# A change to a kernel

A Trainium2 kernel in Tile. Each change is traced through the code before it is run; then its result is given, and at the end why.

## The inputs

From the reference program:

~~~python
D_MODEL = 1024
BATCH = 1
SEQ = 1024
DEPTH = 2
N_MIXERS = 2
HEAD_DIM_A = 64
DIL_GROUPS = ((128, 1), (512, 4), (2048, 16))
HEADS_PER_GROUP_A = 6
N_HEADS_A = HEADS_PER_GROUP_A * len(DIL_GROUPS)
WIDTH_A = N_HEADS_A * HEAD_DIM_A
N_BUCKETS = 32
T5_MAX_DISTANCE = 1024
N_HEADS_B = 16
QK_NOPE_DIM = 64
QK_ROPE_DIM = 32
V_HEAD_DIM = 64
Q_LORA_RANK = 256
KV_LORA_RANK = 128
WIDTH_B = N_HEADS_B * V_HEAD_DIM
IN_B = Q_LORA_RANK + KV_LORA_RANK + QK_ROPE_DIM + WIDTH_B
ROPE_THETA = 10000.0
Q_BLOCK = 128
DEPTH_A = (DEPTH + N_MIXERS - 1) // N_MIXERS
DEPTH_B = DEPTH // N_MIXERS
DEEPNORM_ALPHA = (2.0 * DEPTH) ** 0.25
DEEPNORM_BETA = (8.0 * DEPTH) ** -0.25
LN_EPS = 1e-5
RMS_EPS = 1e-6
NEG_INF = -1e30
DA_HEADS = 4
DA_QK_DIM = 64
DA_V_DIM = 2 * DA_QK_DIM
DA_ROT_DIM = DA_QK_DIM // 4
ROPE_THETA_2 = 500000.0
RET_HEADS = 4
RET_QK_DIM = 32
RET_V_DIM = 2 * RET_QK_DIM
RET_THETA = 10000.0
RET_CHUNK = 128
POOL_GROUPS = 4
POOL_DIM = 64
IN_WIDTH = 2560
D_FF = 2816
def setup_inputs(seed=0):
    out = dict(first_inputs(seed))
    for name, value in second_inputs(seed + 1).items():
        if name != "x":
            out[name + "_2"] = value
    return out
def setup_inputs(seed=0):
    import zlib
    import numpy as np
    out = dict(_drawn_inputs(seed))
    spreads = {}
    factors = {'rel_bias': 8.0, 'ada_b': 8.0, 'b_q_norm': 8.0, 'b_w_uq': 7.866, 'b_kv_norm': 8.0}
    for name, (base, spread) in spreads.items():
        noise = np.random.default_rng([zlib.crc32(name.encode()), seed]).standard_normal(out[name].shape)
        drawn = base * np.exp(spread * noise) if base else spread * noise
        out[name] = __import__('jax').numpy.asarray(drawn.astype(out[name].dtype))
    for name, factor in factors.items():
        out[name] = (out[name] * factor).astype(out[name].dtype)
    return out
~~~

## The kernel

This version passes the check below. Parts that the changes do not touch are left out, as marked.

~~~python
# ... lines 1 to 3 stand in the diff
import concourse.bass as bass
import concourse.bacc as bacc
import concourse.tile as tile
from concourse import bass_utils, mybir
from concourse.masks import make_identity
F32 = mybir.dt.float32
F32R = mybir.dt.float32r
I32 = mybir.dt.int32
AF = mybir.ActivationFunctionType
OP = mybir.AluOpType
AX = mybir.AxisListType
PSUM = bass.MemoryType.PSUM
DRAM = bass.MemoryType.DRAM
P = 128
S = 1024
D = 1024
NT = 8
KT = 8
NEG = -1e30
WA = 1152
DILS = (1, 4, 16)
ALPHA = 4.0 ** 0.25
HB = 16
IN_B = 1440
DFF = 2816
NCT = DFF // P
def host_constants():
# ... lines 31 to 33 left out
    for g, dil in enumerate(DILS):
        for i in range(512):
            off = i - 255
            if abs(off) > 64:
                oh[32, g, i] = 1.0
                continue
            rel = off * dil
# ... lines 41 to 76 left out
    cm = np.where(idx[None, :] <= idx[:, None], 0.0, NEG).astype(f)
# ... lines 78 to 85 left out
class UT:
    def __init__(self, k, name):
        self.hi = [k.ut.tile([P, 4, KT, P], F32R, tag=f"uh{h}", name=f"uh{h}_{name}") for h in range(2)]
        self.lo = [k.ut.tile([P, 4, KT, P], F32R, tag=f"ul{h}", name=f"ul{h}_{name}") for h in range(2)]
    def rhs(self, part, half, kt):
        return (self.hi if part == 0 else self.lo)[half][:, :, kt, :]
    def lhs(self, part, t, kt):
        return (self.hi if part == 0 else self.lo)[t // 4][:, t % 4, kt, :]
class Pools:
    def __init__(self, rest, tags):
        self.rest, self.tags = rest, tags
    def tile(self, shape, dtype, **kw):
        return self.tags.get(kw.get("tag"), self.rest).tile(shape, dtype, **kw)
class TagPool:
    def __init__(self, k, ctx, name, bufs, side):
        self.k, self.ctx, self.name, self.bufs, self.side, self.pools = k, ctx, name, bufs, side, {}
    def reserve(self, *tags):
        for t in tags:
            self.pools[t] = self.k.pool(self.ctx, f"{self.name}_{t}", bufs=self.bufs, side=self.side)
    def tile(self, shape, dtype, **kw):
        t = kw.get("tag") or kw["name"]
        if t.startswith("dconst"):
            return self.pools["dconst"].tile(shape, dtype, **kw)
        if t not in self.pools:
            self.reserve(t)
        return self.pools[t].tile(shape, dtype, **kw)
PASSES = ((1, 0), (0, 0), (0, 1))
class Kern:
    def __init__(self, nc, tc, ins, out):
        self.nc, self.tc, self.i, self.out = nc, tc, ins, out
        self.n = 0
        self.ready = {}
        self.pin = False
        self.ps = Pools(None, {})
    def mm(self, *args, **kw):
        ins = self.nc.tensor.matmul(*args, **kw)
        if self.pin:
            self.tc.keep_in_program_order(ins)
    def tr(self, *args):
        ins = self.nc.tensor.transpose(*args)
        if self.pin:
            self.tc.keep_in_program_order(ins)
    def nm(self, s):
        self.n += 1
        return f"{s}_{self.n}"
    def pool(self, ctx, name, bufs=1, space=None, side="left"):
        kw = {} if space is None else {"space": space}
        if space != DRAM:
            kw["side"] = side
        return ctx.enter_context(self.tc.tile_pool(name=self.nm(name), bufs=bufs, **kw))
    def tags(self, ctx, name, bufs=1, side="left"):
# ... lines 137 to 141 left out
    def pp(self, tag, bufs, shape=None):
        return self.ps.tile(shape or [P, 512], F32, tag=tag, bufs=bufs, name=self.nm(tag))
    def raw(self, shape=None):
        return self.wr.tile(shape or [P, 1024], F32, tag="wr", bufs=5, name=self.nm("wr"))
    def split(self, hi, lo, src, scale=None):
        nc = self.nc
        if scale is None:
            nc.scalar.copy(hi, src)
            nc.vector.tensor_tensor(lo, src, hi.bitcast(F32), OP.subtract)
        else:
            nc.scalar.mul(hi, src, scale)
            nc.vector.scalar_tensor_tensor(lo, src, scale, hi.bitcast(F32), OP.mult, OP.subtract)
    def wsplit(self, hi, lo, raw, eng=None, cut=1):
        self.nc.vector.tensor_copy(hi, raw)
        n = hi.shape[-1] // cut
        for c in range(cut):
            cs = slice(c * n, (c + 1) * n)
            (eng or self.nc.gpsimd).tensor_tensor(lo[..., cs], raw[..., cs], hi[..., cs].bitcast(F32), OP.subtract)
    def bcast_load(self, dst, row):
        self.nc.sync.dma_start(dst, row.partition_broadcast(P))
    def load_w(self, pool, w, c0, n, kts=KT, tag="w", bufs=None, dve=0, cut=1):
        nc = self.nc
        step = min(kts, max(1, 1024 // n))
        res = []
        kw = {} if bufs is None else {"bufs": bufs}
        for k0 in range(0, kts, step):
            m = min(step, kts - k0)
            r = self.raw([P, step, n])
            nc.sync.dma_start(r[:, :m], w[k0 * P:(k0 + m) * P, c0:c0 + n].rearrange("(k p) n -> p k n", p=P))
            hi = pool.tile([P, step, n], F32R, tag=tag + "h", name=self.nm(tag + "h"), **kw)
            lo = pool.tile([P, step, n], F32R, tag=tag + "l", name=self.nm(tag + "l"), **kw)
            eng = nc.vector if dve and (k0 // step) % dve == 0 else nc.gpsimd
            self.wsplit(hi[:, :m], lo[:, :m], r[:, :m], eng, cut)
            res += [(hi[:, j], lo[:, j]) for j in range(m)]
        return res
# ... lines 177 to 188 stand in the diff
        for kt in range(kts):
            for a, b in PASSES:
                self.mm(ps, lhs(b, kt), w[kt][a][:, cols], start=(m == 0), stop=(m == 3 * kts - 1))
                m += 1
    def transposes(self, dst, src, n):
        for k in range(n):
            self.tr(dst[:, k], src[:, k * P:(k + 1) * P], self.ident)
    def to_T(self, src, ut, t):
        for h in range(2):
            ps = self.pp("t", 2, [P, 4, P])
            self.transposes(ps, src[:, h * 512:(h + 1) * 512], 4)
            ks = slice(h * 4, h * 4 + 4)
            self.split(ut.hi[t // 4][:, t % 4, ks], ut.lo[t // 4][:, t % 4, ks], ps)
    def rsqrt(self, y, v, pool, src=None, mul=1.0, eps=0.0):
        nc = self.nc
        t = pool.tile(list(v.shape), F32, tag="rs", bufs=4, name=self.nm("rs"))
        yi = y.bitcast(I32)
        if src is not None:
            nc.vector.tensor_scalar(v, src, mul, eps, OP.mult, OP.add)
        nc.vector.tensor_scalar(yi, v.bitcast(I32), 1, None, OP.arith_shift_right)
        if v.shape[-1] == 1 and len(v.shape) == 2:
            m = pool.tile(list(v.shape), F32, tag="rs2", bufs=4, name=self.nm("rs"))
            nc.vector.tensor_scalar(m, v, -0.5, None, OP.mult)
            nc.vector.tensor_scalar(yi, yi, -1, 0x5F3759DF, OP.mult, OP.add)
            for _ in range(3):
# ... lines 214 to 217 left out
        for _ in range(3):
# ... lines 219 to 221 left out
    def silu2(self, out, src, tmp):
        self.nc.scalar.activation(tmp, src, AF.Tanh, scale=0.5)
        self.nc.vector.scalar_tensor_tensor(out, tmp, 1.0, src, OP.add, OP.mult)
    def rms_rstd(self, src, n, eps, junk, pool):
        nc = self.nc
        ss = pool.tile([P, 1], F32, tag="ss", bufs=4, name=self.nm("ss"))
        nc.scalar.activation(junk, src, AF.Square, accum_out=ss)
# ... lines 229 to 232 left out
    def setup(self, ctx):
# ... lines 234 to 236 left out
        self.ut = self.pool(ctx, "ut")
        self.dr = self.pool(ctx, "dram", space=DRAM)
        self.ident = self.cp.tile([P, P], F32, name="ident")
        make_identity(nc, self.ident)
        self.xs = [self.dr.tile([S, D], F32, name=f"xs{j}") for j in range(2)]
        self.modd = self.dr.tile([4, 1024], F32, name="modd")
    def transposed_columns(self, dst, rows_ap, nrow, pool):
        nc = self.nc
        t = pool.tile([nrow, P], F32, tag="tc", bufs=2, name=self.nm("tc"))
        nc.sync.dma_start(t, rows_ap)
        ps = self.pp("t", 2)
        self.tr(ps[:, :nrow], t, self.ident[:nrow, :nrow])
        nc.vector.tensor_copy(dst, ps[:, :nrow])
    def phase_A(self, x_in):
        nc, i = self.nc, self.i
        with ExitStack() as ctx:
            self.wp = self.tags(ctx, "wp", bufs=3)
            ut = UT(self, "a")
            cs = self.cp.tile([P, KT], F32, name="cs")
            tvd = self.dr.tile([18, 512], F32, name="tvd")
            tbd = self.dr.tile([18, P, 512], F32, name="tbd")
            with ExitStack() as c0:
                tp = self.tags(c0, "a0", side="right")
                self.psum(c0, "txm")
                c8 = tp.tile([P, KT], F32, name="c8")
# ... lines 262 to 265 left out
                for t in range(NT):
                    xt = tp.tile([P, D], F32, tag="xt", bufs=4, name=self.nm("xt"))
                    nc.scalar.dma_start(xt, x_in[t * P:(t + 1) * P, :])
                    for h in range(2):
                        ps = self.pp("x", 4, [P, 4, P])
                        self.transposes(ps, xt[:, h * 512:(h + 1) * 512], 4)
                        dst = xT[:, h * 4:h * 4 + 4, t * P:(t + 1) * P]
                        if h:
                            nc.scalar.copy(dst, ps)
                        else:
                            nc.vector.tensor_copy(dst, ps)
# ... lines 277 to 281 left out
                cz = tp.tile([P, KT + 1, 256], F32, name="cz")
                nc.gpsimd.memset(cz, 0.0)
                for kt in range(KT + 1):
                    nc.gpsimd.tensor_copy(cz[:, kt, ::17], (cs[:, kt:kt + 1] if kt < KT else self.ones).to_broadcast([P, 16]))
                acc = tp.tile([P, 2, 1024], F32, name="acc")
                mp = self.pp("m", 1, [16, P])
                self.ready[0] = self.load_w(self.wp, i["a_w_in"][0], 0, P)
                def add_rows(j, kt, src, start=False, stop=False):
                    for q in range(8):
                        c = j * 8 + q
                        self.mm(mp, cz[:, kt, c * 16:c * 16 + 16], src[:, q * P:(q + 1) * P],
                                         start=start and c == 0, stop=stop and c == 15)
                KD = 6
                for kt in range(KT):
                    for j in range(2):
# ... lines 297 to 300 left out
                        elif kt == 0:
                            nc.vector.tensor_scalar(acc[:, j], r, cs[:, 0:1], None, OP.mult)
                        else:
                            nc.vector.scalar_tensor_tensor(acc[:, j], r, cs[:, kt:kt + 1], acc[:, j], OP.mult, OP.add)
                for j in range(2):
                    add_rows(j, KT, acc[:, j], stop=True)
                row = tp.tile([16, P], F32, name="row")
                nc.vector.tensor_copy(row, mp)
                mt = self.pp("t", 2)
                self.tr(mt[:, :16], row, self.ident[:16, :16])
                nc.vector.tensor_tensor(mc, mc, mt[:, :16], OP.add)
                for kt in range(KT):
                    xm = tp.tile([P, S], F32, tag="xt", bufs=4, name=self.nm("xm"))
                    nc.vector.tensor_scalar(xm, xT[:, kt], mc[:, 8 + kt:9 + kt], mc[:, kt:kt + 1], OP.mult, OP.add)
                    for h in range(2):
                        hs = slice(h * 512, (h + 1) * 512)
                        nc.scalar.activation(ut.hi[h][:, :, kt], xT[:, kt, hs], AF.Identity,
                                             bias=mc[:, kt:kt + 1], scale=mc[:, 8 + kt:9 + kt])
                        eng = nc.gpsimd if h and kt % 2 else nc.vector
                        eng.tensor_tensor(ut.lo[h][:, :, kt], xm[:, hs].rearrange("p (t n) -> p t n", n=P),
                                          ut.hi[h][:, :, kt].bitcast(F32), OP.subtract)
# ... lines 322 to 324 left out
                nc.vector.memset(rb[32:33, :], NEG)
                nc.scalar.dma_start(rb[:32, :], i["rel_bias"])
                tvs = []
                for g in range(3):
                    ps = self.pp("x", 4)
                    self.mm(ps[:6, :], rb[:, g * 6:(g + 1) * 6], oh[:, g, :], start=True, stop=True)
                    tvs.append(tp.tile([6, 512], F32, tag="tv", bufs=3, name=self.nm("tv")))
                    nc.vector.tensor_copy(tvs[g], ps[:6, :])
                for g in range(3):
                    nc.sync.dma_start(tvd[g * 6:(g + 1) * 6, :], tvs[g])
                    nc.sync.dma_start(tbd[g * 6:(g + 1) * 6],
                                      tvd[g * 6:(g + 1) * 6, None, :].to_broadcast([6, P, 512]))
            self.psum(ctx, "tg")
            c1 = ExitStack()
            self.psum(c1, "", "so")
            ag = self.tags(ctx, "ag")
            lp = Pools(self.tags(c1, "al", side="right"), {t: ag for t in ("sg", "wb", "xs", "o")})
            yT = self.dr.tile([WA, S], F32, name="yTa")
            std = self.dr.tile([3, S, 12], F32, name="std")
            wtd = self.dr.tile([3, 3, 2, S], F32, name="wtd")
# ... lines 345 to 391 stand in the diff
            r = self.raw()
            nc.sync.dma_start(r, i["ada_w"][layer, kt * P:(kt + 1) * P, part * 1024:(part + 1) * 1024])
            if kt == 0:
# ... lines 395 to 400 stand in the diff
            qs = slice(q * 512, (q + 1) * 512)
            ps = self.pp("t", 2)
            self.mm(ps[:1], self.ones, acc[:, qs], start=True, stop=True)
            if part == 1:
                nc.vector.scalar_tensor_tensor(ab[:, qs], ps[:1], 1.0, ab[:, qs], OP.add, OP.add)
            else:
# ... lines 407 to 413 stand in the diff
        def perm(ap):
            return ap.rearrange("p (i d) -> p d i", d=dil)
        def flat(ap):
# ... lines 417 to 496 stand in the diff
                                                   OP.mult, OP.add)
                else:
# ... lines 499 to 550 stand in the diff
        nc.sync.dma_start(st, std[hp].rearrange("(t p) (a g s) -> p t a g s", p=P, a=2, g=3))
        mn = lp.tile([P, NT, 2], F32, tag="st1", bufs=1, name=self.nm("st1"))
        e = lp.tile([P, NT, 2, 3], F32, tag="st2", bufs=1, name=self.nm("st2"))
        z = lp.tile([P, NT, 2, 3], F32, tag="st3", bufs=1, name=self.nm("st3"))
        zz = lp.tile([P, NT, 2], F32, tag="st4", bufs=1, name=self.nm("st4"))
        nc.vector.tensor_reduce(mn, st[:, :, :, :, 0], AX.X, OP.min)
        for g in range(3):
            nc.vector.tensor_tensor(e[:, :, :, g], mn, st[:, :, :, g, 0], OP.subtract)
        nc.scalar.activation(e, e, AF.Exp)
        for g in range(3):
            nc.vector.tensor_tensor(z[:, :, :, g], e[:, :, :, g], st[:, :, :, g, 1], OP.mult)
        nc.vector.tensor_reduce(zz, z, AX.X, OP.add)
        nc.vector.reciprocal(zz, zz)
        for g in range(3):
            nc.vector.tensor_tensor(z[:, :, :, g], e[:, :, :, g], zz, OP.mult)
        for g in range(3):
            for a in range(2):
                nc.sync.dma_start(wtd[hp, g, a, :].rearrange("(t p) -> p t", p=P), z[:, :, a, g])
    def rope_pairs(self, eng, a, b, cos, sin, pool, shp):
# ... lines 570 to 576 left out
    def phase_B(self, ut):
        nc, i = self.nc, self.i
        w_in = i["b_w_in"][0]
        sgd = self.dr.tile([1024, S], F32, name="sgd")
        yT = self.dr.tile([1024, S], F32, name="yTb")
        rd = self.dr.tile([HB, S], F32, name="rdb")
        with ExitStack() as ctx:
            kp = self.tags(ctx, "bk")
            cr = ExitStack()
            rp = self.tags(cr, "bl", side="right")
            lat = [rp.tile([P, 3, S], F32R, name=self.nm("lat")) for _ in range(2)]
            kbuf = [[kp.tile([96, S], F32R, name=self.nm("kb")) for _ in range(2)] for _ in range(4)]
            rope = kp.tile([P, NT, 2, 16], F32, name="rope32")
            nc.sync.dma_start(rope, i["k_rope32"])
            with ExitStack() as c1:
                gp = self.tags(c1, "b1g", bufs=2)
                c0 = ExitStack()
                lp = self.tags(c0, "b1", side="right")
                self.psum(c1, "tn", "g")
# ... lines 596 to 598 left out
                w = self.load_w(lp, w_in, 0, 416, tag="wb", bufs=4)
                for t in range(NT):
                    ps = self.pp("n", 2)
                    self.gemm_N(ps[:, :416], w, slice(0, 416), lambda b, kt: ut.lhs(b, t, kt))
# ... lines 603 to 606 left out
                    for j, (a, n) in enumerate(((0, 256), (256, 128))):
                        nc.scalar.activation(junk[:, :n], ps[:, a:a + n], AF.Square, accum_out=ss[:, j:j + 1])
                        nc.vector.tensor_scalar(ss[:, j:j + 1], ss[:, j:j + 1], 1.0 / n, 1e-6, OP.mult, OP.add)
                    self.rsqrt(rr, ss, lp)
                    for j, (a, n) in enumerate(((0, 256), (256, 128))):
                        nc.vector.scalar_tensor_tensor(c[:, a:a + n], ps[:, a:a + n], rr[:, j:j + 1], gq[:, a:a + n],
                                                       OP.mult, OP.mult)
                    nc.scalar.copy(c[:, 384:416], ps[:, 384:416])
# ... lines 615 to 618 left out
                    self.tr(tp[:32, 3, :], c[:, 384:416], self.ident)
                    ts = slice(t * P, (t + 1) * P)
                    self.split(lat[0][:, :, ts], lat[1][:, :, ts], tp[:, :3])
                    self.split(kbuf[0][0][64:96, ts], kbuf[0][1][64:96, ts], tp[:32, 3])
                c0.close()
                for j in range(8):
                    ps = [self.pp("g", 4) for _ in range(2)]
                    self.gemm_T(self.load_w(gp, w_in, 416 + j * P, P), ut, ps)
                    sg = gp.tile([P, S], F32, tag="sg", bufs=1, name=self.nm("sg"))
                    for h in range(2):
                        th = gp.tile([P, 512], F32, tag="th", bufs=2, name=self.nm("th"))
# ... lines 630 to 635 left out
            parts = [(list(range(a, b)), yb[a:b]) for a, b in ((0, 4), (4, 6), (6, 7), (7, 8))]
            ct = ExitStack()
# ... lines 638 to 640 left out
            with ExitStack() as c2:
                tail = self.mla_heads(c2, cr, lat, kbuf, rope, sgd, yT, rd, begin_tail)
        return self.tail_finish(ct, tail, parts[1:], i["b_w_out"][0], self.xs[0], 1)
    def mla_heads(self, ctx, cr, lat, kbuf, rope, sgd, yT, rd, begin_tail):
        nc, i = self.nc, self.i
        lp = self.tags(ctx, "b2")
# ... lines 647 to 651 left out
        def quad_w(qd):
# ... lines 653 to 659 left out
            vt = self.ut.tile([P, NT, 4, P], F32R, tag=("uh1", "ul1")[qd % 2], name=self.nm("v"))
            quad[qd] = (qr, wv, vt, wq)
        def quad_q(qd, t, ps):
            qr, _, _, wq = quad[qd]
# ... lines 664 to 668 left out
        def quad_v(qd, t, ps):
            _, wv, vt, _ = quad[qd]
# ... lines 671 to 674 left out
        def pair_k(qd, pr, half):
            wv = quad[qd][1]
            hs = slice(half * 512, (half + 1) * 512)
# ... lines 678 to 680 left out
            for a in range(2):
                kb = kbuf[pr * 2 + a]
                self.split(kb[0][0:64, hs], kb[1][0:64, hs], ps[a * 64:(a + 1) * 64])
        def pair_o(j):
            sg = lp.tile([P, S], F32, tag="sgb", bufs=1, name=self.nm("sg"))
            nc.sync.dma_start(sg, sgd[j * P:(j + 1) * P, :])
            pair[j] = (sg, lp.tile([P, S], F32, tag="ob", bufs=2, name=self.nm("o")))
        def head_qT(head, h):
            if h == 0:
                head_q[head] = [lp.tile([96, NT, P], F32R, tag=n, bufs=2, name=self.nm(n)) for n in ("qh", "ql")]
            qh, ql = head_q[head]
# ... lines 692 to 696 left out
        def scores(n):
            head, t = divmod(n, NT)
            if t == 0:
                stats[head] = lp.tile([P, NT], F32, tag="smb", bufs=2, name=self.nm("sm"))
            qh, ql = head_q[head]
            kh, kl = kbuf[head % 4]
            sp = self.pp("s", 2, [P, 1024])
            for half in range(2):
                hs = slice(half * 512, (half + 1) * 512)
                for m, (x, y) in enumerate(((ql, kh), (qh, kh), (qh, kl))):
                    self.mm(sp[:, hs], x[:, t, :], y[:, hs], start=(m == 0), stop=(m == 2))
            nm = lp.tile([P, 1], F32, tag="nmb", bufs=4, name=self.nm("nm"))
            nc.vector.tensor_reduce(nm, sp, AX.X, OP.max, negate=True)
            pe = lp.tile([P, S], F32, tag="pe", bufs=2, name=self.nm("pe"))
            nc.scalar.activation(pe, sp, AF.Exp, bias=nm, accum_out=stats[head][:, t:t + 1])
            probs[n] = pe
        def transpose(n):
            qp = n // 2
            if n % 2 == 0:
                outs[qp] = self.ut.tile([P, 2, KT, 256], F32R, tag=("uh0", "ul0")[qp % 2], name=self.nm("pt"))
            pt, pe = outs[qp], probs.pop(n)
            qs = slice(n % 2 * P, (n % 2 + 1) * P)
            for h in range(2):
                tp = self.pp("t", 2, [P, 4, P])
                self.transposes(tp, pe[:, h * 512:(h + 1) * 512], 4)
                ks = slice(h * 4, h * 4 + 4)
                self.split(pt[:, 0, ks, qs], pt[:, 1, ks, qs], tp)
        def values(qp, part):
            head = qp // 4
            hq, a = head % 4, head % 2
            pt, vt, o = outs[qp], quad[head // 4][2], pair[head // 2][1]
# ... lines 728 to 742 left out
        def finish(head):
            sm = stats.pop(head)
            nc.vector.tensor_scalar(sm, sm, 2.0, None, OP.mult)
            nc.vector.reciprocal(sm, sm)
            nc.sync.dma_start(rd[head].rearrange("(t p) -> p t", p=P), sm)
            if head % 2:
                j = head // 2
                sg, o = pair.pop(j)
                rb = self.raw()
                for b in range(2):
                    nc.sync.dma_start(rb[b * 64:(b + 1) * 64, :], rd[j * 2 + b].partition_broadcast(64))
                nc.gpsimd.tensor_tensor(sg, sg, rb, OP.mult)
                nc.gpsimd.tensor_tensor(o, o, sg, OP.mult)
                nc.sync.dma_start(yT[j * P:(j + 1) * P, :], o)
# ... lines 757 to 764 left out
        self.pin = True
        for n in range(NQ + 4):
            head, t = divmod(n, NT)
# ... lines 768 to 773 left out
            more = head + 2 < HB and qd * 4 + 4 < HB
# ... lines 775 to 794 left out
            if n == NQ - NT - 1:
                tail = begin_tail()
        self.pin = False
# ... lines 798 to 801 left out
        for n, kt in enumerate(kts):
# ... lines 803 to 808 left out
    def tail_begin(self, ctx, parts, w_out, layer, eng):
        pool = self.tags(ctx, "fe", side="right")
        if layer == 0:
            self.psum(ctx, "", "y")
        gate = self.raw()
        self.bcast_load(gate, self.modd[0] if layer == 0 else self.modd[3])
        w = self.tail_weights(pool, w_out, [k for ks, _ in parts for k in ks], gate, eng)
        return pool, gate, w, parts
    def tail_finish(self, ctx, early, late, w_out, x_res, layer):
        nc, i = self.nc, self.i
        ut = UT(self, f"n{layer}")
# ... lines 820 to 895 left out
        w_in = i["w_in_2"][l]
# ... lines 897 to 971 left out
        qk = lp.tile([P, NT, 256], F32, name="rqk")
        sg = lp.tile([P, NT, 256], F32, name="rsg")
# ... lines 974 to 1001 left out
        for half in range(2):
# ... lines 1003 to 1067 left out
        rs = lp.tile([P, NT, 4], F32, name=self.nm("rrs"))
# ... lines 1069 to 1077 left out
    def diff_attention(self, dp, wn, l, ut, w_in, mixd, late_pool, begin_tail, more_tail):
# ... lines 1079 to 1099 left out
        vs = []
# ... lines 1101 to 1108 left out
        lp = late_pool()
# ... lines 1110 to 1121 left out
        def project(n):
            h, t = divmod(n, NT)
            ps = self.pp("g", 2)[:, :256]
            self.gemm_N(ps, wq[h], slice(0, 256), lambda b, kt: ut.lhs(b, t, kt))
            c = dp.tile([P, 6, 64], F32, tag="dc", bufs=3, name=self.nm("dc"))
            nc.scalar.mul(c[:, 0:2].rearrange("p a b -> p (a b)"), ps[:, :P], 0.125)
            nc.scalar.copy(c[:, 2:].rearrange("p (a e) b -> p a e b", a=2),
                           ps[:, P:].rearrange("p (a b) -> p a b", a=2)[:, :, None, :].to_broadcast([P, 2, 2, 64]))
            self.rope_pairs(nc.gpsimd, c[:, :, 0:8], c[:, :, 8:16],
                            rope[:, t, 0, None, :].to_broadcast([P, 6, 8]),
                            rope[:, t, 1, None, :].to_broadcast([P, 6, 8]), dp, [P, 6, 8])
            raw_qk[n] = c
# ... lines 1134 to 1152 left out
        def scores(n, m):
            h, t = divmod(n, NT)
            W = (t + 1) * P
# ... lines 1156 to 1179 left out
        def transpose(n, half):
            t = n % NT
            if half * 4 > t:
                return
            m = min(4, t + 1 - half * 4)
            hi, lo = (lp.tile([P, 4, P], F32R, tag=f"dp{x}{half}", bufs=1, name=self.nm("dp")) for x in "hl")
            tp = self.pp("t", 2, [P, 4, P])
            self.transposes(tp, ex[n][0][0][:, half * 512:], m)
            self.split(hi[:, :m], lo[:, :m], tp[:, :m])
            pt.setdefault(n, []).extend((hi[:, j], lo[:, j]) for j in range(m))
# ... lines 1190 to 1208 left out
        def finish(n):
            h, t = divmod(n, NT)
            if n >= 0 and t % 4 == 3:
                oa, ss = oas.pop(n // 4)
                rr = lp.tile([P, 4], F32, tag="drr", bufs=2, name=self.nm("drr"))
                nc.vector.tensor_scalar(ss, ss, 1.0 / P, 1e-6, OP.mult, OP.add)
                self.rsqrt(rr, ss, lp)
                for j in range(4):
                    nc.vector.scalar_tensor_tensor(oa[:, j], oa[:, j], rr[:, j:j + 1], gs, OP.mult, OP.mult)
                nc.sync.dma_start(mixd[(t - 3) * P:(t + 1) * P, h * P:(h + 1) * P].rearrange("(t p) n -> p t n", p=P), oa)
        NQ = 4 * NT
        load_qk(0)
        self.pin = True
# ... lines 1222 to 1244 left out
        self.pin = False
# ... lines 1246 to 1260 left out
        ut = UT(self, f"m{l}")
        w_early, _, raws, ys = early
# ... lines 1263 to 1325 left out
    def phase_mlp(self, l, ut, x_res, last):
        nc, i = self.nc, self.i
        G = 2
# ... lines 1329 to 1421 left out
        ut, xd = k.phase_A(ins["x"][0])
# ... lines 1423 to 1425 left out
        ut, xd = k.phase_B(ut)
# ... lines 1427 to 1445 left out
    res = bass_utils.run_bass_kernel_spmd(nc, [arrays], core_ids=[0])
    return np.asarray(res.results[0]["out"]).reshape(1, S, D)
~~~

## The check

Each version is built for the chip and then run in the instruction-level simulator with its race detector on. The run must end, and the outputs must be finite and agree with the reference within bounds. A version can fail by a data race, a semaphore race, a deadlock, NaN or inf, wrong values, a read of memory that it has not written, or a refusal by the build. The simulator fills memory that was never written with NaN and refuses most reads of bytes that still belong to an earlier tile. Tile gives a tile its slot at its first write; tiles of one tag take their slots in the order in which the code first writes them, while other ready work may be reordered; a deadlock over slots is found when the kernel is built. The race detector takes semaphore waits and drains, with what follows from them, as order. Queue order serves between TensorE's matmuls and transposes, except in the row-tile case below; on another engine it does not order a compute instruction's write after an earlier compute instruction's read, whatever the distance. It also counts as data races, when nothing orders them, two engines on one PSUM bank and 32-partition quadrant, reads included; two matmuls from different row tiles of one tiling mode into one bank and quadrant; and two Pool instructions in which different Q7 cores both read or both write the same 16 partitions, the cores being counted from each operand's start partition. A wait on an engine's compute instruction covers its earlier compute instructions. Most reads of SBUF or PSUM bytes last written under another tensor's name are refused, padding included.

## Change 1, to the kernel above

~~~diff
--- before.py
+++ after.py
@@ -1,3 +1,4 @@
+import itertools
 import math
 from contextlib import ExitStack, contextmanager
 import numpy as np
@@ -177,12 +178,13 @@
     def gemm_T(self, w, ut, out, cols=slice(0, P)):
         nc = self.nc
         for half in range(2):
-            n = 0
-            for kt in range(KT):
-                for a, b in PASSES:
-                    self.mm(out[half], w[kt][a][:, cols], ut.rhs(b, half, kt),
-                                     start=(n == 0), stop=(n == 3 * KT - 1))
-                    n += 1
+            self.gemm_T_half(w, ut, half, out[half], cols)
+    def gemm_T_half(self, w, ut, half, ps, cols=slice(0, P)):
+        n = 0
+        for kt in range(KT):
+            for a, b in PASSES:
+                self.mm(ps, w[kt][a][:, cols], ut.rhs(b, half, kt), start=(n == 0), stop=(n == 3 * KT - 1))
+                n += 1
     def gemm_N(self, ps, w, cols, lhs, kts=KT):
         nc = self.nc
         m = 0
@@ -345,47 +347,86 @@
             parts = [([3 * g + hp for g in range(3)], yT.rearrange("(g h p) n -> h g p n", g=3, p=P)[hp])
                      for hp in range(3)]
             w_in = i["a_w_in"][0]
-            mod_jobs = [(0, 2), (1, 0), (1, 1), (1, 2)]
-            for hp in range(3):
-                os = []
-                for g in range(3):
-                    os.append(self.dil_group(lp, ut, w_in, hp, g, tbd, std))
-                    if mod_jobs:
-                        self.mod_job(lp, cs, *mod_jobs.pop(0))
-                self.dil_weights(lp, hp, std, wtd)
-                if hp == 1:
-                    self.load_conv(lp)
-                gws = [self.load_w(self.wp, w_in, 3 * WA + g * 384 + hp * P, P) for g in range(3)]
-                if hp == 2:
-                    c1.close()
-                    ct = ExitStack()
-                    tail = self.tail_begin(ct, parts[:2], i["a_w_out"][0], 0, nc.vector)
-                for g in range(3):
-                    c0 = g * 384 + hp * P
-                    ps = [self.pp("g", 2) for _ in range(2)]
-                    self.gemm_T(gws[g], ut, ps)
-                    sg = lp.tile([P, S], F32, tag="sg", bufs=2, name=self.nm("sg"))
-                    for h in range(2):
-                        hs = slice(h * 512, (h + 1) * 512)
-                        th = lp.tile([P, 512], F32, tag="xs", bufs=3, name=self.nm("th"))
-                        self.silu2(sg[:, hs], ps[h], th)
-                    wb = lp.tile([P, S], F32, tag="wb", bufs=1, name=self.nm("wb"))
-                    for a in range(2):
-                        nc.sync.dma_start(wb[a * 64:(a + 1) * 64, :], wtd[hp, g, a, :].partition_broadcast(64))
-                    nc.vector.tensor_tensor(sg, sg, wb, OP.mult)
-                    nc.gpsimd.tensor_tensor(sg, sg, os[g], OP.mult)
-                    nc.sync.dma_start(yT[c0:c0 + P, :], sg)
+            groups = [(hp, g) for hp in range(3) for g in range(3)]
+            qkv = {}
+            fills = {j: self.dil_project(lp, ut, w_in, *groups[j], qkv) for j in range(9)}
+            for _ in fills[0]:
+                pass
+            mods = {0: (0, 2), 1: (1, 0), 2: (1, 1), 4: (1, 2)}
+            conv = self.load_conv(lp)
+            self.pin = True
+            os, pend = {}, []
+            def step(job):
+                if job:
+                    job.scores()
+                if pend:
+                    pend[0].transpose()
+                yield
+                if pend:
+                    pend.pop().values()
+                if job:
+                    pend.append(job)
+            for j, (hp, g) in enumerate(groups):
+                jobs = self.dil_batches(lp, hp, g, tbd, std, qkv[j], os)
+                more = [fills[j + 1]] if j < 8 else []
+                if hp and g == 0:
+                    more = [self.dil_gate(lp, ut, w_in, hp - 1, gg, os, wtd, yT) for gg in range(3)] + more
+                if j == 3:
+                    more.append(conv)
+                steps = {0: 7, 1: 7, 2: 7, 3: 21, 6: 13}.get(j, 7 if j < 8 else 0)
+                more = itertools.chain(*more)
+                done = 0
+                acc = self.mod_sum(lp, cs, *mods[j]) if j in mods else None
+                for m, job in enumerate(jobs):
+                    for _ in step(job):
+                        while done * len(jobs) < steps * (m + 1):
+                            next(more, None)
+                            done += 1
+                    if m == 0 and hp and g == 0:
+                        self.dil_weights(lp, hp - 1, std, wtd)
+                for _ in more:
+                    pass
+                if acc is not None:
+                    self.mod_row(lp, acc, *mods[j])
+            for _ in step(None):
+                pass
+            self.dil_weights(lp, 2, std, wtd)
+            self.pin = False
+            c1.close()
+            ct = ExitStack()
+            tail = self.tail_begin(ct, parts[:2], i["a_w_out"][0], 0, nc.vector)
+            for g in range(3):
+                for _ in self.dil_gate(lp, ut, w_in, 2, g, os, wtd, yT):
+                    pass
         return self.tail_finish(ct, tail, parts[2:], i["a_w_out"][0], x_in, 0)
+    def dil_gate(self, lp, ut, w_in, hp, g, os, wtd, yT):
+        nc = self.nc
+        c0 = g * 384 + hp * P
+        w = self.load_w(self.wp, w_in, 3 * WA + c0, P)
+        ps = [self.pp("g", 2) for _ in range(2)]
+        sg = lp.tile([P, S], F32, tag="sg", bufs=2, name=self.nm("sg"))
+        for h in range(2):
+            self.gemm_T_half(w, ut, h, ps[h])
+            th = lp.tile([P, 512], F32, tag="xs", bufs=3, name=self.nm("th"))
+            self.silu2(sg[:, h * 512:(h + 1) * 512], ps[h], th)
+            yield
+        wb = lp.tile([P, S], F32, tag="wb", bufs=1, name=self.nm("wb"))
+        for a in range(2):
+            nc.sync.dma_start(wb[a * 64:(a + 1) * 64, :], wtd[hp, g, a, :].partition_broadcast(64))
+        nc.vector.tensor_tensor(sg, sg, wb, OP.mult)
+        nc.gpsimd.tensor_tensor(sg, sg, os[hp, g], OP.mult)
+        nc.sync.dma_start(yT[c0:c0 + P, :], sg)
     def load_conv(self, lp):
         i = self.i
         self.cw = []
         for l in range(2):
             cw = self.cp.tile([P, 4, 2 * NCT], F32, name=f"cw{l}")
-            for j in range(3):
-                self.transposed_columns(cw[:, j], i["conv_w_2"][l, j].rearrange("(c p) -> c p", p=P), 2 * NCT, lp)
-            self.transposed_columns(cw[:, 3], i["conv_b_2"][l].rearrange("(c p) -> c p", p=P), 2 * NCT, lp)
             self.cw.append(cw)
-    def mod_job(self, lp, cs, layer, part):
+            for j in range(4):
+                row = i["conv_w_2"][l, j] if j < 3 else i["conv_b_2"][l]
+                self.transposed_columns(cw[:, j], row.rearrange("(c p) -> c p", p=P), 2 * NCT, lp)
+                yield
+    def mod_sum(self, lp, cs, layer, part):
         nc, i = self.nc, self.i
         acc = lp.tile([P, 1024], F32, tag="wb", bufs=1, name=self.nm("macc"))
         for kt in range(KT):
@@ -395,6 +436,9 @@
                 nc.vector.tensor_scalar(acc, r, cs[:, 0:1], None, OP.mult)
             else:
                 nc.vector.scalar_tensor_tensor(acc, r, cs[:, kt:kt + 1], acc, OP.mult, OP.add)
+        return acc
+    def mod_row(self, lp, acc, layer, part):
+        nc, i = self.nc, self.i
         ab = lp.tile([1, 1024], F32, tag="sg", bufs=2, name=self.nm("mab"))
         nc.sync.dma_start(ab, i["ada_b"][layer, None, part * 1024:(part + 1) * 1024])
         for q in range(2):
@@ -407,7 +451,7 @@
                 nc.vector.tensor_tensor(ab[:, qs], ps[:1], ab[:, qs], OP.add)
         slot = {(0, 2): 0, (1, 0): 1, (1, 1): 2, (1, 2): 3}[(layer, part)]
         nc.sync.dma_start(self.modd[slot, None, :], ab)
-    def dil_group(self, lp, ut, w_in, hp, g, tbd, std):
+    def dil_project(self, lp, ut, w_in, hp, g, res):
         nc = self.nc
         dil = DILS[g]
         c0 = g * 384 + hp * P
@@ -417,80 +461,117 @@
             return ap.rearrange("p (d i) -> p d i", d=dil)
         hl = S // dil // 2
         halves = [slice(0, hl), slice(hl, 2 * hl)]
-        def project(wc):
+        out = res[hp * 3 + g] = []
+        def project(wc, evac):
             w = self.ready.pop(wc + c0, None) or self.load_w(self.wp, w_in, wc + c0, P)
-            ps = [self.pp("g", 2) for _ in range(2)]
-            self.gemm_T(w, ut, ps)
-            return ps
-        qk = []
+            for h in range(2):
+                ps = self.pp("g", 2)
+                self.gemm_T_half(w, ut, h, ps)
+                evac(h, perm(ps))
+                yield
         for nme, wc in (("q", 0), ("k", WA)):
-            ps = project(wc)
             if g == 2:
                 t = lp.tile([P, S], F32, tag=nme + "h", bufs=2, name=self.nm(nme + "f"))
-                for h in range(2):
-                    if nme == "q":
-                        nc.scalar.copy(flat(t)[:, :, halves[h]], perm(ps[h]))
-                    else:
-                        nc.vector.tensor_copy(flat(t)[:, :, halves[h]], perm(ps[h]))
-                qk.append((t, None))
+                out.append((t, None))
+                copy = nc.scalar.copy if nme == "q" else nc.vector.tensor_copy
+                yield from project(wc, lambda h, ps: copy(flat(t)[:, :, halves[h]], ps))
             else:
                 hi = lp.tile([P, S], F32R, tag=nme + "h", bufs=2, name=self.nm(nme + "h"))
                 lo = lp.tile([P, S], F32R, tag=nme + "l", bufs=2, name=self.nm(nme + "l"))
-                for h in range(2):
-                    self.split(flat(hi)[:, :, halves[h]], flat(lo)[:, :, halves[h]], perm(ps[h]))
-                qk.append((hi, lo))
-        ps = project(2 * WA)
+                out.append((hi, lo))
+                yield from project(wc, lambda h, ps: self.split(flat(hi)[:, :, halves[h]], flat(lo)[:, :, halves[h]], ps))
         vt = lp.tile([P, S], F32, tag="vt", bufs=1, name=self.nm("vt"))
-        for h in range(2):
-            nc.scalar.copy(flat(vt)[:, :, halves[h]], perm(ps[h]))
+        yield from project(2 * WA, lambda h, ps: nc.scalar.copy(flat(vt)[:, :, halves[h]], ps))
         vh = lp.tile([P, NT, P], F32R, tag="vh", bufs=2, name=self.nm("vh"))
         vl = lp.tile([P, NT, P], F32R, tag="vl", bufs=2, name=self.nm("vl"))
+        out.append((vh, vl))
         for h in range(2):
             tp = self.pp("t", 2, [P, 4, P])
             self.transposes(tp, vt[:, h * 512:(h + 1) * 512], 4)
             self.split(vh[:, h * 4:h * 4 + 4], vl[:, h * 4:h * 4 + 4], tp)
-        (qh, ql), (kh, kl) = qk
-        o = lp.tile([P, S], F32, tag="o", bufs=3, name=self.nm("o"))
-        for a in range(2):
-            head = g * 6 + hp * 2 + a
-            r0 = a * 64
-            T = lp.tile([P, 384], F32, tag="T", bufs=2, name=self.nm("T"))
-            src = tbd[head]
-            nc.sync.dma_start(T, bass.AP(src.tensor, src.offset + 127, [[511, P], [1, 384]]))
-            if g == 2:
-                nc.vector.memset(T[0:64, 192:256], NEG)
-                nc.vector.memset(T[64:128, 128:192], NEG)
-            bat = []
-            if g == 0:
-                bat.append((64, 128, [(0, 0, 64), (960, 896, 0)], [T[0:64, 128:256], T[0:64, 64:192]]))
-                for j0 in (1, 3, 5, 7):
-                    js = [j for j in (j0, j0 + 1) if j < 8]
-                    bat.append((128, 256, [(128 * j - 64, 128 * j - 128, 128 * j) for j in js], [T[:, 64:320]]))
-            elif g == 1:
-                for qt in range(2):
-                    bs = T[:, 128:384] if qt == 0 else T[:, 0:256]
-                    for ph in (0, 2):
-                        bat.append((128, 256, [(p * 256 + qt * P, p * 256, p * 256 + qt * P)
-                                               for p in (ph, ph + 1)], [bs]))
-            else:
-                for j0 in (0, 4):
-                    bat.append((128, 128, [(j * P, j * P, j * P) for j in range(j0, j0 + 4)], [T[:, 128:256]]))
-            nmx = lp.tile([P, 9], F32, tag="nmx", bufs=2, name=self.nm("nmx"))
-            sm = lp.tile([P, 9], F32, tag="sm", bufs=2, name=self.nm("sm"))
-            ops = self.pp("o", 1, [P, 1024])
-            col = 0
-            for rows, wd, tl, bias in bat:
+        yield
+    def dil_batches(self, lp, hp, g, tbd, std, qkv, os):
+        nc = self.nc
+        dil = DILS[g]
+        kern = self
+        def perm(ap):
+            return ap.rearrange("p (i d) -> p d i", d=dil)
+        def flat(ap):
+            return ap.rearrange("p (d i) -> p d i", d=dil)
+        o = os[hp, g] = lp.tile([P, S], F32, tag="o", bufs=3, name=self.nm("o"))
+        class Head:
+            def __init__(self, a):
+                self.a, self.r0 = a, a * 64
+                T = lp.tile([P, 384], F32, tag="T", bufs=2, name=kern.nm("T"))
+                src = tbd[g * 6 + hp * 2 + a]
+                nc.sync.dma_start(T, bass.AP(src.tensor, src.offset + 127, [[511, P], [1, 384]]))
+                if g == 2:
+                    nc.vector.memset(T[0:64, 192:256], NEG)
+                    nc.vector.memset(T[64:128, 128:192], NEG)
+                bat = []
+                if g == 0:
+                    bat.append((64, 128, [(0, 0, 64), (960, 896, 0)], [T[0:64, 128:256], T[0:64, 64:192]]))
+                    for j0 in (1, 3, 5, 7):
+                        js = [j for j in (j0, j0 + 1) if j < 8]
+                        bat.append((128, 256, [(128 * j - 64, 128 * j - 128, 128 * j) for j in js], [T[:, 64:320]]))
+                elif g == 1:
+                    for qt in range(2):
+                        bs = T[:, 128:384] if qt == 0 else T[:, 0:256]
+                        for ph in (0, 2):
+                            bat.append((128, 256, [(p * 256 + qt * P, p * 256, p * 256 + qt * P)
+                                                   for p in (ph, ph + 1)], [bs]))
+                else:
+                    for j0 in (0, 4):
+                        bat.append((128, 128, [(j * P, j * P, j * P) for j in range(j0, j0 + 4)], [T[:, 128:256]]))
+                self.nmx = lp.tile([P, 9], F32, tag="nmx", bufs=2, name=kern.nm("nmx"))
+                self.sm = lp.tile([P, 9], F32, tag="sm", bufs=2, name=kern.nm("sm"))
+                self.ops = None
+                col = 0
+                self.jobs = []
+                for n, b in enumerate(bat):
+                    self.jobs.append(Job(self, col, n == len(bat) - 1, *b))
+                    col += len(b[2])
+            def finish(self):
+                ops, a, nmx, sm = self.ops, self.a, self.nmx, self.sm
+                orow = o[self.r0:self.r0 + 64, :]
+                if g == 0:
+                    nc.scalar.mul(orow[:, 0:960], ops[:64, 64:1024], 0.5)
+                    nc.vector.tensor_scalar(orow[:, 960:1024], ops[:64, 0:64], 0.5, None, OP.mult)
+                else:
+                    nc.scalar.mul(perm(orow), flat(ops[:64, :]), 0.5)
+                for sidx, tl_ in ((0, nmx), (1, sm)):
+                    c = a * 6 + g * 2 + sidx
+                    dst = std[hp]
+                    if g == 0:
+                        nc.sync.dma_start(dst[0:64, c:c + 1], tl_[:64, 0:1])
+                        nc.sync.dma_start(dst[960:1024, c:c + 1], tl_[:64, 1:2])
+                        nc.sync.dma_start(dst[64:960, c].rearrange("(t p) -> p t", p=P), tl_[:, 2:9])
+                    elif g == 1:
+                        for qt in range(2):
+                            nc.sync.dma_start(dst[qt * 512:(qt + 1) * 512, c].rearrange("(p h) -> p h", h=4),
+                                              tl_[:, qt * 4:qt * 4 + 4])
+                    else:
+                        v = dst[:, c].rearrange("(p j e) -> e p j", e=2, j=8)
+                        for e in range(2):
+                            nc.sync.dma_start(v[e], tl_[e * 64:(e + 1) * 64, 0:8])
+        class Job:
+            def __init__(self, head, col, last, rows, wd, tl, bias):
+                self.head, self.col, self.last, self.rows, self.wd, self.tl, self.bias = head, col, last, rows, wd, tl, bias
+                self.nblk = wd // P
+            def scores(self):
+                rows, wd, tl, bias, col, hd = self.rows, self.wd, self.tl, self.bias, self.col, self.head
+                (qh, ql), (kh, kl) = qkv[:2]
+                rs = slice(hd.r0, hd.r0 + 64)
                 nb = len(tl)
-                sp = self.pp("s", 2, [P, 512 // wd, wd])
+                sp = kern.pp("s", 2, [P, 512 // wd, wd])
                 for j, (q0, k0, _) in enumerate(tl):
                     if g == 2:
-                        self.mm(sp[:rows, j, :], qh[r0:r0 + 64, q0:q0 + rows], kh[r0:r0 + 64, k0:k0 + wd],
-                                         start=True, stop=True)
+                        kern.mm(sp[:rows, j, :], qh[rs, q0:q0 + rows], kh[rs, k0:k0 + wd], start=True, stop=True)
                     else:
                         for n, (x, y) in enumerate(((ql, kh), (qh, kh), (qh, kl))):
-                            self.mm(sp[:rows, j, :], x[r0:r0 + 64, q0:q0 + rows],
-                                             y[r0:r0 + 64, k0:k0 + wd], start=(n == 0), stop=(n == 2))
-                xs = lp.tile([P, 512 // wd, wd], F32, tag="xs", bufs=3, name=self.nm("xs"))
+                            kern.mm(sp[:rows, j, :], x[rs, q0:q0 + rows], y[rs, k0:k0 + wd],
+                                    start=(n == 0), stop=(n == 2))
+                xs = self.xs = lp.tile([P, 512 // wd, wd], F32, tag="xs", bufs=3, name=kern.nm("xs"))
                 if len(bias) == 1:
                     nc.vector.scalar_tensor_tensor(xs[:rows, :nb], sp[:rows, :nb], 0.125,
                                                    bias[0][:, None, :].to_broadcast([rows, nb, wd]),
@@ -499,52 +580,38 @@
                     for j in range(nb):
                         nc.vector.scalar_tensor_tensor(xs[:rows, j], sp[:rows, j], 0.125, bias[j],
                                                        OP.mult, OP.add)
-                nc.vector.tensor_reduce(nmx[:rows, col:col + nb], xs[:rows, :nb], AX.X, OP.max, negate=True)
+                nc.vector.tensor_reduce(hd.nmx[:rows, col:col + nb], xs[:rows, :nb], AX.X, OP.max, negate=True)
                 for j in range(nb):
-                    nc.scalar.activation(xs[:rows, j], xs[:rows, j], AF.Exp, bias=nmx[:rows, col + j:col + j + 1],
-                                         accum_out=sm[:rows, col + j:col + j + 1])
-                nblk = wd // P
-                tpz = self.pp("t", 2, [P, 4, P])
+                    nc.scalar.activation(xs[:rows, j], xs[:rows, j], AF.Exp, bias=hd.nmx[:rows, col + j:col + j + 1],
+                                         accum_out=hd.sm[:rows, col + j:col + j + 1])
+            def transpose(self):
+                rows, nb, nblk = self.rows, len(self.tl), self.nblk
+                tp = kern.pp("t", 2, [P, 4, P])
                 for j in range(nb):
                     for b in range(nblk):
-                        self.tr(tpz[:, j * nblk + b, :rows], xs[:rows, j, b * P:(b + 1) * P],
-                                            self.ident[:rows, :rows])
-                pth = lp.tile([P, 4, P], F32R, tag="pth", bufs=2, name=self.nm("pth"))
-                ptl = lp.tile([P, 4, P], F32R, tag="ptl", bufs=2, name=self.nm("ptl"))
+                        kern.tr(tp[:, j * nblk + b, :rows], self.xs[:rows, j, b * P:(b + 1) * P],
+                                kern.ident[:rows, :rows])
+                self.ph = lp.tile([P, 4, P], F32R, tag="pth", bufs=2, name=kern.nm("pth"))
+                self.pl = lp.tile([P, 4, P], F32R, tag="ptl", bufs=2, name=kern.nm("ptl"))
                 m = nb * nblk
-                self.split(pth[:, :m, :rows], ptl[:, :m, :rows], tpz[:, :m, :rows])
-                for j, (q0, k0, op) in enumerate(tl):
+                kern.split(self.ph[:, :m, :rows], self.pl[:, :m, :rows], tp[:, :m, :rows])
+            def values(self):
+                hd, rows, nblk = self.head, self.rows, self.nblk
+                vh, vl = qkv[2]
+                if hd.ops is None:
+                    hd.ops = kern.pp("o", 1, [P, 1024])
+                vs = slice(hd.r0, hd.r0 + 64)
+                for j, (q0, k0, op) in enumerate(self.tl):
                     n = 0
                     for b in range(nblk):
                         kb = k0 // P + b
-                        vs = slice(r0, r0 + 64)
-                        for x, y in ((vl, pth), (vh, pth), (vh, ptl)):
-                            self.mm(ops[:64, op:op + rows], x[:, kb, vs], y[:, j * nblk + b, :rows],
-                                             start=(n == 0), stop=(n == 3 * nblk - 1))
+                        for x, y in ((vl, self.ph), (vh, self.ph), (vh, self.pl)):
+                            kern.mm(hd.ops[:64, op:op + rows], x[:, kb, vs], y[:, j * nblk + b, :rows],
+                                    start=(n == 0), stop=(n == 3 * nblk - 1))
                             n += 1
-                col += nb
-            orow = o[r0:r0 + 64, :]
-            if g == 0:
-                nc.scalar.mul(orow[:, 0:960], ops[:64, 64:1024], 0.5)
-                nc.vector.tensor_scalar(orow[:, 960:1024], ops[:64, 0:64], 0.5, None, OP.mult)
-            else:
-                nc.scalar.mul(perm(orow), flat(ops[:64, :]), 0.5)
-            for sidx, tl_ in ((0, nmx), (1, sm)):
-                c = a * 6 + g * 2 + sidx
-                dst = std[hp]
-                if g == 0:
-                    nc.sync.dma_start(dst[0:64, c:c + 1], tl_[:64, 0:1])
-                    nc.sync.dma_start(dst[960:1024, c:c + 1], tl_[:64, 1:2])
-                    nc.sync.dma_start(dst[64:960, c].rearrange("(t p) -> p t", p=P), tl_[:, 2:9])
-                elif g == 1:
-                    for qt in range(2):
-                        nc.sync.dma_start(dst[qt * 512:(qt + 1) * 512, c].rearrange("(p h) -> p h", h=4),
-                                          tl_[:, qt * 4:qt * 4 + 4])
-                else:
-                    v = dst[:, c].rearrange("(p j e) -> e p j", e=2, j=8)
-                    for e in range(2):
-                        nc.sync.dma_start(v[e], tl_[e * 64:(e + 1) * 64, 0:8])
-        return o
+                if self.last:
+                    hd.finish()
+        return [job for a in range(2) for job in Head(a).jobs]
     def dil_weights(self, lp, hp, std, wtd):
         nc = self.nc
         st = lp.tile([P, NT, 2, 3, 2], F32, tag="st", bufs=1, name=self.nm("st"))
~~~

### Trace

1. Hunks, in order.
- `import itertools` is added.
- `gemm_T` is split into `gemm_T_half`, one PSUM tile per half.
- The phase A loop becomes a software pipeline. `fills` (generators of `dil_project`), `step`, `more`, `steps`, `dil_gate` and `mod_sum`/`mod_row` are interleaved, with `self.pin = True`. It touches DRAM `std`, `wtd`, `yT`, SBUF tags `o`, `sg`, `xs`, `wb`, `T`, `nmx`, `sm`, `pth`, `ptl`, `qh`..`vl`, and PSUM tags `g`, `s`, `t`, `o`.
- `load_conv` becomes a generator with one yield per transposed row.
- `mod_job` is split in two.
- `dil_group` becomes `dil_project` plus `dil_batches` with `Head` and `Job`.

2. `gemm_T` and `gemm_T_half`: 8 k-tiles times 3 passes is 24 matmuls, `start` at n=0, `stop` at n=23. Accumulation flags and operands match the old loop. Closed.

3. `dil_project`: `yield from project(wc, lambda h, ps: ...)` runs each `evac` before the next rebinding of `t`, `hi` or `lo`, so the late-bound closures see the right tiles. `halves[h]` comes from the same call. Yields: 2 for q, 2 for k, 2 for v, and 1 at the end, so 7. `self.ready.pop(wc + c0, None)` takes key 0 only for q of group 0. `fills[0]` is drained before the loop, so `qkv[0]` has three entries. Each later `fills[j+1]` is drained by `for _ in more` in iteration j, so `qkv[j+1]` is complete before its scores. Closed.

4. Job counts. g=0: `bat` has 1 + 4 = 5 entries per head, so 10 jobs. g=1: 2 x 2 = 4 per head, 8 jobs. g=2: 2 per head, 4 jobs. `col` ends at 2+2+2+2+1 = 9, 8 and 8, which fit `[P, 9]`.

5. Slots of `T`, `nmx`, `sm`. `dil_batches` builds both heads at once, two `T` DMAs, with `bufs=2`. Do these need a slot still wanted by a later instruction? The only `T` readers are in `scores`, and all scores of group j-1 are written before group j's `dil_batches`. For `nmx`/`sm`, the first write of group j head 0 needs head 0 of j-1, whose `finish` is already written. Head 1 of j needs head 1 of j-1, which finishes in the first step of j. No cycle.

6. PSUM `o`, one buffer. `hd.ops` is taken at a head's first `values`. The previous head's `finish` follows its last `values`, which precedes this one in code. `pend` holds one job, so only one head's accumulator is open. `pth`/`ptl` are used at once after `transpose`. Closed.

7. `xs` with 3 buffers: current job, pending job, and `th` of a gate. Each `th` is consumed inside `silu2`, and the pending `xs` is read by `transpose` before the yield. Closed.

8. `qh`..`vl`, 2 buffers: during group j, `fills[j+1]` writes the other slot. The last job of j-1 still needs `vh` of j-1 in its `values`, in the first step of j. Fill j+1 writes `vh` only at its seventh advance. With 4 jobs and 7 steps (g=2), m=0 gives 2 advances (0<7, 4<7, 8 not <7), so that write comes later. With gates in front it is later still. Closed.

9. `std` and `wtd` ordering. `dil_weights(hp-1)` needs the last head of group (hp-1, 2) to have finished. That `finish` is in `pend.pop().values()`, after the yield of step m=0 of group (hp, 0). The code therefore calls, after the step loop, `if m == 0 and hp and g == 0: self.dil_weights(lp, hp - 1, std, wtd)`. So `std` is complete when it is read. But `wtd` has a reader, `nc.sync.dma_start(wb[...], wtd[hp, g, a, :].partition_broadcast(64))` in `dil_gate`. Can a gate reach that line before the call?

10. Group j=3, (hp, g) = (1, 0). `more = [gate0, gate1, gate2] + [fills[4]]`, then `conv`. Yields are 6 + 7 + 8 = 21, which matches `3: 21`. Jobs: 10. At m=0 the loop is `while done * len(jobs) < steps * (m + 1)`, that is done*10 < 21. done=0: 0<21, advance. done=1: 10<21, advance. done=2: 20<21, advance. done=3: 30<21 is false. So there are three advances, all inside the body of `for _ in step(job)`.

11. The three advances, on `dil_gate(..., hp=0, g=0)`.
- First: `load_w`, half 0 matmuls, `silu2`, yield.
- Second: half 1, yield.
- Third: resumes after the last yield, so it issues `wb` and two DMAs from `wtd[0, 0, a, :]`, multiplies, and stores `yT`. The generator ends and the chain enters gate 1 to its first yield.

Only then does `step` resume to run `pend.pop().values()`, and only after that is `dil_weights(lp, 0, ...)` called. Its `nc.sync.dma_start(wtd[hp, g, a, :]...)` is the only writer of `wtd` among the printed lines. `wtd` comes fresh from `self.dr.tile([3, 3, 2, S], ...)`, with no earlier write. The gate's read is thus traced before the tile's first write.

12. Does dependency tracking repair it? Dependencies follow the order in which code issues accesses: the read precedes the write, so the write waits for the read as a write-after-read. Nothing makes the read wait for a later write. The bytes are unwritten.

13. Group j=6 as a cross-check: steps 13, 10 jobs; m=0: 0<13, 10<13, 20 not <13, so two advances. The third comes at m=1, after `dil_weights(1)`. That group is right. The last gates follow `dil_weights(lp, 2, ...)`. Only j=3 is early, because `conv` raised its count to 21.

14. Could a slot deadlock at build come first? `o`, 3 buffers: o(1,0) is first written in `finish` of head 0, issued in the step of m=5. By then gate 0, the reader of o(0,0), is in code. `sg`, 2 buffers: gate 2 needs gate 0's store, already issued. `wb`, 1 buffer: `macc` of j=0, 1, 2 ends in `mod_row` before the next use; j=3 has no mod job; j=4 comes after the gates. `g`, 2 buffers: a gate takes two, but writes and evacuates each half in turn. No cycle appears.

15. `load_conv` as a generator appends `cw` before filling it and is drained in j=3, before later phases. Its `t`-tagged PSUM tiles are evacuated at once. Closed.

16. Weighing. The early read of `wtd[0, 0]` is certain on every schedule, since it comes from trace order. The forecast is a failure on memory not yet written. NaN through `wb` into `sg` and `yT` would be its consequence if the read itself were not refused, so that is second. Deadlock is a remote alternative, should an unallocated tile be treated so.

Verdict before the run: it reads memory that it has not written, or goes out of bounds (chance of passing: 4 in 100).

### Result

The version produced NaN or inf.

~~~text
NonfiniteError: wtd_475 has 65536 nan elements, 100%
~~~

## Trying a fix

Steps 10 to 12 found it. The message's `wtd_475` is the tile of `wtd[0, 0, a, :]`; 65536 is 64 broadcast rows of 1024, all unwritten. This repair leaves group 3 two advances at m=0; the call cannot move ahead of `finish`, and here `3: 21` yields.

~~~diff
--- before.py
+++ after.py
@@ -374,5 +374,5 @@
                 if j == 3:
                     more.append(conv)
-                steps = {0: 7, 1: 7, 2: 7, 3: 21, 6: 13}.get(j, 7 if j < 8 else 0)
+                steps = {0: 7, 1: 7, 2: 7, 3: 20, 6: 13}.get(j, 7 if j < 8 else 0)
                 more = itertools.chain(*more)
                 done = 0
~~~

With 20, group 3 tests 0 < 20, 10 < 20 and 20 < 20, so gate 0 has only issued its two halves when `dil_weights(0)` is traced; its third advance comes at m=1. The drain `for _ in more` runs the remaining item, the last `conv` row. Group 6 already makes two advances. `o(1, 0)` is still first written at m=5, after gate 0 reads `o(0, 0)`. A fault hidden behind the NaN remains the main risk. Chance of passing: 86 in 100.

The patched version passed the check.

The run confirms that two advances before `dil_weights(0)` suffice, and no hidden fault appeared; it was not run on a chip. The patch cures the fault: gate 0's read now follows the `wtd` writes. It gives up one paced advance, since the last `conv` row moves to the drain after the job loop. The order still rests on counts: group 6 holds with 13, but neither place is guarded against a later increase.

## Why change 1 failed

Tile takes its dependencies from the order in which the code issues accesses. A write traced after a read waits for that read, and nothing makes the read wait for the write. The kernel before change 1 called `self.dil_weights(lp, hp, std, wtd)` ahead of its gate loop, so every `wtd` read followed its writes.

A chip would be harmed too: the gate would multiply by whatever DRAM held (not run), because the program itself puts the read before the write.

The trace in hindsight. The forecast named the cause rightly: steps 10 and 11 decided it. The run reports it as NaN in `wtd_475`, the tile that the gate reads, and not as NaN through `wb` into `sg` and `yT`, the form that step 16 ranked "second". Step 6's "used at once" is not exact: `values` comes after the `yield` of `step`, and the generator advances are traced between `transpose` and it; the two buffers of `pth` and `ptl` hold all the same. Step 13's reading of j=3 as the only early group is borne out by the patched version, which passed with only that group's count changed. Step 14's doubt about a build deadlock is settled, since the kernel was built and ran to this read.

To carry over. When work is moved into generators advanced from inside a loop, count the advances that are traced before each call that writes what the generators read, and check that none of them reaches a read whose write is traced later; Tile orders accesses only as the code issues them.
